# A change to a kernel

A Trainium2 kernel in raw Bass for eight cores. Each change is traced through the code before it is run; then its result is given, and at the end why.

## The inputs

From the reference program:

~~~python
D_MODEL = 1024
BATCH = 4
SEQ = 4096
DEPTH = 1
D_PLE = 256
D_MIX = 2 * D_MODEL
D_SSM = D_MIX // 2
D_CONF = D_MIX - D_SSM
SSM_HEAD_DIM = 64
SSM_HEADS = D_SSM // SSM_HEAD_DIM
SSM_GROUPS = 2
SSM_HPG = SSM_HEADS // SSM_GROUPS
SSM_STATE = 128
SSM_CONV_K = 4
CHUNK = 128
CONF_K = 31
LN_EPS = 1e-5
RMS_EPS = 1e-5
COLS = (D_SSM,
        D_SSM,
        SSM_GROUPS * SSM_STATE,
        SSM_GROUPS * SSM_STATE,
        SSM_HEADS,
        2 * D_CONF,
        D_CONF)
D_IN_PROJ = sum(COLS)
SPLITS = tuple(int(s) for s in np.cumsum(COLS)[:-1])
DEEPNORM_ALPHA = (2.0 * DEPTH) ** 0.25
DEEPNORM_BETA = (8.0 * DEPTH) ** -0.25
def setup_inputs(seed: int = 0) -> dict:
    key = jax.random.key(seed)
    ks = jax.random.split(key, 26)
    nrm = jax.random.normal
    f32 = jnp.float32
    x = nrm(ks[0], (BATCH, SEQ, D_MODEL), f32)
    p = nrm(ks[1], (DEPTH, BATCH, SEQ, D_PLE), f32)
    ln_emb_g = 1.0 + 0.02 * nrm(ks[2], (D_MODEL,), f32)
    ln_emb_b = 0.02 * nrm(ks[3], (D_MODEL,), f32)
    w_in = nrm(ks[4], (DEPTH, D_MODEL, D_IN_PROJ), f32) * D_MODEL ** -0.5
    d_xbc = D_SSM + 2 * SSM_GROUPS * SSM_STATE
    ssm_conv_w = nrm(ks[5], (DEPTH, SSM_CONV_K, d_xbc), f32) * SSM_CONV_K ** -0.5
    ssm_conv_b = 0.02 * nrm(ks[6], (DEPTH, d_xbc), f32)
    dt0 = jnp.exp(jax.random.uniform(ks[7], (DEPTH, SSM_HEADS), f32, np.log(1e-3), np.log(1e-1)))
    dt_bias = dt0 + jnp.log(-jnp.expm1(-dt0))
    a_log = jnp.log(jax.random.uniform(ks[8], (DEPTH, SSM_HEADS), f32, 1.0, 16.0))
    d_skip = 1.0 + 0.1 * nrm(ks[9], (DEPTH, SSM_HEADS), f32)
    ssm_norm_g = 1.0 + 0.02 * nrm(ks[10], (DEPTH, D_SSM), f32)
    b_glu = 0.02 * nrm(ks[11], (DEPTH, 2 * D_CONF), f32)
    conf_conv_w = nrm(ks[12], (DEPTH, CONF_K, D_CONF), f32) * CONF_K ** -0.5
    conf_conv_b = 0.02 * nrm(ks[13], (DEPTH, D_CONF), f32)
    conf_ln_g = 1.0 + 0.02 * nrm(ks[14], (DEPTH, D_CONF), f32)
    conf_ln_b = 0.02 * nrm(ks[15], (DEPTH, D_CONF), f32)
    w_out = nrm(ks[16], (DEPTH, D_MIX, D_MODEL), f32) * (DEEPNORM_BETA * (2.0 / (D_MIX + D_MODEL)) ** 0.5)
    b_out = 0.02 * nrm(ks[17], (DEPTH, D_MODEL), f32)
    ln1_g = 1.0 + 0.02 * nrm(ks[18], (DEPTH, D_MODEL), f32)
    ln1_b = 0.02 * nrm(ks[19], (DEPTH, D_MODEL), f32)
    w_ple_gate = nrm(ks[20], (DEPTH, D_MODEL, D_MODEL), f32) * D_MODEL ** -0.5
    w_ple_proj = nrm(ks[21], (DEPTH, D_PLE, D_MODEL), f32) * (DEEPNORM_BETA * (2.0 / (D_PLE + D_MODEL)) ** 0.5)
    ln2_g = 1.0 + 0.02 * nrm(ks[22], (DEPTH, D_MODEL), f32)
    ln2_b = 0.02 * nrm(ks[23], (DEPTH, D_MODEL), f32)
    return {"x": x, "p": p, "ln_emb_g": ln_emb_g, "ln_emb_b": ln_emb_b, "w_in": w_in,
            "ssm_conv_w": ssm_conv_w, "ssm_conv_b": ssm_conv_b, "dt_bias": dt_bias,
            "a_log": a_log, "d_skip": d_skip, "ssm_norm_g": ssm_norm_g, "b_glu": b_glu,
            "conf_conv_w": conf_conv_w, "conf_conv_b": conf_conv_b, "conf_ln_g": conf_ln_g,
            "conf_ln_b": conf_ln_b, "w_out": w_out, "b_out": b_out, "ln1_g": ln1_g,
            "ln1_b": ln1_b, "w_ple_gate": w_ple_gate, "w_ple_proj": w_ple_proj,
            "ln2_g": ln2_g, "ln2_b": ln2_b}
~~~

## The kernel

This version passes the check below. Parts that the changes do not touch are left out, as marked.

~~~python
import numpy as np
from contextlib import ExitStack
import concourse.bass as bass
import concourse.mybir as mybir
from concourse.bass_utils import run_bass_kernel_spmd
F32 = mybir.dt.float32
BF16 = mybir.dt.bfloat16
I32 = mybir.dt.int32
AF = mybir.ActivationFunctionType
ALU = mybir.AluOpType
D_MODEL = 1024
SEQ = 4096
# ... lines 13 to 17 left out
LN_EPS = 1e-5
# ... lines 19 to 27 left out
    def mark(self, ins):
        ins.then_inc(self.sem, 1)
        self.n += 1
    def wait(self, eng):
        if self.n > 0:
            eng.wait_ge(self.sem, self.n)
def seed_rsqrt(e, ve, y, n):
    return e.tensor_scalar(out=y[:, 0:n].bitcast(I32), in0=ve[:, 0:n].bitcast(I32), scalar1=-0.5, scalar2=MAGIC, op0=ALU.mult,
                           op1=ALU.add)
def newton(e, tk, ve, y, tb, n):
    for it in range(2):
        tk.mark(e.tensor_tensor(out=tb[:, 0:n], in0=y[:, 0:n], in1=y[:, 0:n], op=ALU.mult))
        tk.wait(e)
        tk.mark(e.tensor_tensor(out=tb[:, 0:n], in0=tb[:, 0:n], in1=ve[:, 0:n], op=ALU.mult))
        tk.wait(e)
        tk.mark(e.tensor_scalar(out=tb[:, 0:n], in0=tb[:, 0:n], scalar1=-0.5, scalar2=1.5, op0=ALU.mult, op1=ALU.add))
        tk.wait(e)
        last = e.tensor_tensor(out=y[:, 0:n], in0=y[:, 0:n], in1=tb[:, 0:n], op=ALU.mult)
        if it == 0:
            tk.mark(last)
            tk.wait(e)
    return last
def newton_stt(e, tk, ve, y, tb, n):
    for it in range(2):
        tk.mark(e.tensor_tensor(out=tb[:, 0:n], in0=y[:, 0:n], in1=y[:, 0:n], op=ALU.mult))
        tk.wait(e)
        tk.mark(e.scalar_tensor_tensor(out=tb[:, 0:n], in0=tb[:, 0:n], scalar=-0.5, in1=ve[:, 0:n], op0=ALU.mult, op1=ALU.mult))
        tk.wait(e)
        last = e.scalar_tensor_tensor(out=y[:, 0:n], in0=tb[:, 0:n], scalar=1.5, in1=y[:, 0:n], op0=ALU.add, op1=ALU.mult)
        if it == 0:
            tk.mark(last)
            tk.wait(e)
    return last
class Shared:
    pass
def newsem(nc, sems, name):
    sems.append(nc.alloc_semaphore(name=name))
# ... lines 65 to 68 left out
def sb(nc, st, name, shape, dt, side=None):
    if side is None:
        return st.enter_context(nc.sbuf_tensor(name if name.endswith("_s") else name + "_s", list(shape), dt))
    return st.enter_context(nc.sbuf_tensor(name if name.endswith("_s") else name + "_s", list(shape), dt, side=side))
def hilo_rows(e, tk, dst, f1, hf, c0, n):
    tk.mark(e.tensor_copy(out=dst[0:1, c0:c0 + n], in_=f1[0:1, 0:n]))
    tk.mark(e.tensor_copy(out=dst[32:33, c0:c0 + n], in_=f1[32:33, 0:n]))
    tk.wait(e)
    tk.mark(e.tensor_copy(out=hf[32:33, 0:n], in_=dst[32:33, c0:c0 + n]))
    tk.wait(e)
    return e.tensor_tensor(out=dst[32:33, c0:c0 + n], in0=f1[32:33, 0:n], in1=hf[32:33, 0:n], op=ALU.subtract)
def phase_ssd(nc, g):
    st = ExitStack()
# ... lines 82 to 96 left out
    xn = [sb(nc, st, f"xn{j}", [128, 2, 1024], BF16) for j in range(2)]
    bst = [sb(nc, st, f"bst{j}", [128, 2, 6], F32) for j in range(2)]
    mv = [sb(nc, st, f"mv{j}", [128, 2, 2], F32) for j in range(3)]
# ... lines 100 to 106 stand in the diff
    xdt = [sb(nc, st, f"xdt{j}", [128, 1024], BF16) for j in range(2)]
    xdd = [sb(nc, st, f"xdd{j}", [128, 1024], BF16) for j in range(2)]
    B_tm = [sb(nc, st, f"B_tm{j}", [128, 256], BF16) for j in range(2)]
    cbm = [sb(nc, st, f"cbm{j}", [128, 256], F32) for j in range(2)]
    R = [sb(nc, st, f"R{j}", [51, 2048], BF16) for j in range(2)]
# ... lines 112 to 133 left out
    uh = dead[:, 2048:2304].rearrange("p (i f t) -> p i f t", i=8, f=4)
    sgh = dead[:, 2304:2368].bitcast(F32)
    def N(name):
        return newsem(nc, sems, "A_" + name)
    const_ld, xin_ld = N("const_ld"), [N(f"xin_ld{j}") for j in range(6)]
    wx_ld, wb_ld, wc_ld, wdt_ld, wz_ld = [N(f"wx_ld{j}") for j in range(4)], N("wb_ld"), N("wc_ld"), N("wdt_ld"), N("wz_ld")
    ident, konst, dg4, dDk, rk, abc_ok, dh_ok = N("ident"), N("konst"), N("dg4"), N("dDk"), N("rk"), N("abc_ok"), N("dh_ok")
    st_ok, rs_ok, xn_ok, lnT, hT_ok, hal_cp = N("st_ok"), N("rs_ok"), N("xn_ok"), N("lnT"), N("hT_ok"), N("hal_cp")
    pj, raw_ok, conv, xc_ok, zd, gz_ok = N("pj"), N("raw_ok"), N("conv"), N("xc_ok"), N("zd"), N("gz_ok")
    dtr, v_ok, e_ok, adt_ok, cum, exi_ok, ex_ok = N("dtr"), N("v_ok"), N("e_ok"), N("adt_ok"), N("cum"), N("exi_ok"), N("ex_ok")
    dec_ok, wpre_ok, chl, chl_ok = N("dec_ok"), N("wpre_ok"), N("chl"), N("chl_ok")
    t3_ok, t3_st, L_ld, R_ld = N("t3_ok"), N("t3_st"), N("L_ld"), [N("R_ld0"), N("R_ld1")]
    xT, bT, xdt_ok, xdd_ok, btm_ok, cbm_ok = N("xT"), N("bT"), N("xdt_ok"), N("xdd_ok"), N("btm_ok"), N("cbm_ok")
    seg, lq_ok, mt_ok, yoff, yo_ev, yd, yt_ok = N("seg"), N("lq_ok"), N("mt_ok"), N("yoff"), N("yo_ev"), N("yd"), N("yt_ok")
    snew, sdec, sadd, sbf_ok = N("snew"), N("sdec"), N("sadd"), N("sbf_ok")
# ... lines 149 to 155 stand in the diff
    def n0(q):
        return 10 * q if q <= 4 else 40 + 12 * (q - 4)
    T_AT = {1: 2, 3: 3, 5: 4, 7: 5, 9: 6, 11: 7, 14: 8, 17: 9, 20: 10, 23: 11, 30: 12, 33: 13, 40: 14, 43: 15}
# ... lines 159 to 163 left out
    def XC(q):
        return x_g if q == 2 else x_c[(q + 1) % 2] if q >= 3 else x_c[q]
# ... lines 166 to 173 left out
    def sp(e):
# ... lines 175 to 178 left out
        def load_R(c):
# ... lines 180 to 184 left out
            e.dma_start(out=R[c % 2][48:51, :].rearrange("r (h l) -> r h l", h=16),
# ... lines 186 to 199 left out
            e.dma_start(out=g.YS_d[:, :, mi * 128:(mi + 1) * 128], in_=ysT[c % 2][:, :, :]).then_inc(ys_st[c % 2], 16)
        def store_u(i):
# ... lines 202 to 208 stand in the diff
            load_x(i)
        load_L(4)
        load_R(16)
        load_R(17)
        for s in range(5, 9):
            for h in range(2):
# ... lines 215 to 220 left out
                if c0 >= 18:
                    store_ys(c0 - 2)
                    store_ys(c0 - 1)
# ... lines 224 to 239 stand in the diff
        tkp.mark(e.affine_select(out=g.identf[:, :], in_=g.identf[:, :], pattern=[[-1, 128]], compare_op=ALU.not_equal,
                                 fill=1.0, base=0, channel_multiplier=1))
        for j in range(4):
# ... lines 243 to 249 left out
        def ln_chain(r):
            e.wait_ge(st_ok, 2 * r + 2)
            y = g.rstd[:, 2 * r:2 * r + 2]
            m = mv[r % 3]
            tkp.mark(e.tensor_scalar_add(out=lve[:, :], in0=m[:, :, 1], scalar1=LN_EPS))
            tkp.mark(e.tensor_scalar_mul(out=lnm[:, :], in0=m[:, :, 0], scalar1=-1.0))
            tkp.wait(e)
            tkp.mark(seed_rsqrt(e, lve, y, 2))
            tkp.wait(e)
            tkp.mark(newton(e, tkp, lve, y, ltb, 2))
            tkp.wait(e)
            e.tensor_tensor(out=g.nmr[:, 2 * r:2 * r + 2], in0=lnm[:, :], in1=y, op=ALU.mult).then_inc(rs_ok, 1)
            e.wait_ge(rs_ok, r + 1)
# ... lines 263 to 302 left out
        e.tensor_scalar(out=NEGM[:, :, :], in0=U[:, :].unsqueeze(1).to_broadcast([128, 4, 128]), scalar1=30000.0, scalar2=-30000.0,
                        op0=ALU.mult, op1=ALU.add).then_inc(rk, 1)
        for j in range(2):
            tkp.mark(e.memset(R[j][:, :], 0.0))
            tkp.mark(e.memset(L[j][:, :, :], 1.0))
            for r in range(3):
                tkp.wait(e)
                ins = e.affine_select(out=R[j][:, :].rearrange("p (h l) -> p h l", h=16),
                                      in_=R[j][:, :].rearrange("p (h l) -> p h l", h=16), pattern=[[-1, 16], [0, 128]],
# ... lines 312 to 320 left out
        for s in range(5, 9):
            if s == 5:
                e.dma_start(out=g.taps[:, :, :], in_=g.c31s_d[:, :, :]).then_inc(g.tap_ld, 16)
                for t_, d_ in ((g.bga, g.bga_d), (g.bgb, g.bgb_d)):
                    e.dma_start(out=t_[:, :], in_=d_[:, :]).then_inc(g.tap_ld, 16)
                d32 = dfm32[:, :]
                tkp.mark(e.tensor_tensor(out=d32, in0=g.identf[:, 0:32], in1=g.identf[:, 32:64], op=ALU.add))
                tkp.wait(e)
                tkp.mark(e.tensor_tensor(out=d32, in0=d32, in1=g.identf[:, 64:96], op=ALU.add))
                tkp.wait(e)
                tkp.mark(e.tensor_tensor(out=d32, in0=d32, in1=g.identf[:, 96:128], op=ALU.add))
# ... lines 332 to 336 left out
            for h in range(2):
# ... lines 338 to 375 left out
                tkp.mark(e.tensor_scalar(out=rve[:, :], in0=ss[pr % 2][:, :], scalar1=1.0 / 512.0, scalar2=RMS_EPS,
                                         op0=ALU.mult, op1=ALU.add))
                tkp.wait(e)
                tkp.mark(seed_rsqrt(e, rve, y, 4))
                tkp.wait(e)
                newton(e, tkp, rve, y, rtb, 4).then_inc(rms_ok, 1)
# ... lines 382 to 393 left out
    def dve(e):
        def stats(i):
            e.wait_ge(xin_ld[i % 6], 16 * (i // 6 + 1))
            if i >= 6:
                e.wait_ge(rs_ok, i // 2 - 2)
            if i >= 2:
                e.wait_ge(st_ok, i - 1)
            for c in range(2):
                tkd.mark(e.bn_stats(out=bst[i % 2][:, c, :], in_=big[:, i % 6, c * 512:(c + 1) * 512]))
            tkd.wait(e)
            e.bn_aggr(out=mv[(i // 2) % 3][:, i % 2, :], in_=bst[i % 2][:, :, :]).then_inc(st_ok, 1)
        def hT_evac(r):
# ... lines 406 to 413 left out
            for k in range(8):
                ins = e.tensor_scalar(out=g.hT[:, q % 4, k, (r % 2) * 256:(r % 2) * 256 + 256].rearrange("p (a t) -> p a t", a=2),
                                      in0=src[:, :, k, :], scalar1=g.g0fm[:, k:k + 1], scalar2=g.b0fm[:, k:k + 1],
                                      op0=ALU.mult, op1=ALU.add)
# ... lines 418 to 439 left out
        def soft_a(src, n, c0):
            k = n // 16
            tkd.wait(e)
            tkd.mark(e.tensor_tensor(out=v3(v_[:, 0:n], k), in0=v3(src, k), in1=dtb[:, :].unsqueeze(1).to_broadcast([128, k, 16]),
                                     op=ALU.add))
# ... lines 445 to 496 left out
        def dt_b(q):
            e.wait_ge(e_ok, q - 2)
            if q >= 6:
                e.wait_ge(yd, 2 * 4 * (q - 5))
# ... lines 501 to 508 left out
        def xdt_ev(c):
            mi, q = c - 16, c // 4
            e.wait_ge(xT, c + 1)
            if mi >= 2:
                e.wait_ge(xdd_ok, min(c - 1, 31))
                e.wait_ge(yd, 2 * (mi - 1))
# ... lines 515 to 525 left out
        def mt(c, qq):
# ... lines 527 to 529 left out
            if qq == 0:
                e.wait_ge(cbm_ok, mi + 1)
                if mi >= 2:
                    e.wait_ge(yd, 2 * (mi - 1))
# ... lines 534 to 549 left out
        def yd_add(c):
            mi = c - 16
            for gg in range(2):
                e.wait_ge(yd, 2 * mi + gg + 1)
                e.wait_ge(yo_ev, 2 * mi + gg + 1)
                sl = slice(gg * 512, (gg + 1) * 512)
                e.tensor_tensor(out=yt[c % 2][:, sl], in0=yt[c % 2][:, sl], in1=g.PS[6 + gg][:, :],
                                op=ALU.add).then_inc(yt_ok, 1)
        def s_add(c):
            mi = c - 16
            e.wait_ge(sdec, mi + 1)
            for gg in range(2):
                e.wait_ge(snew, 32 + 2 * mi + gg + 1)
                sl = slice(gg * 512, (gg + 1) * 512)
                e.tensor_tensor(out=S[:, sl], in0=S[:, sl], in1=g.PS[4 + gg][:, :], op=ALU.add).then_inc(sadd, 1)
        def glu(i):
# ... lines 566 to 573 left out
            if i >= 2:
                e.wait_ge(u_st[i % 2], 16 * (i // 2))
            e.scalar_tensor_tensor(out=u_fm[i % 2], in0=g.PS[1][:, :].rearrange("p (t f) -> p f t", f=4), scalar=g.bga[:, i:i + 1],
                                   in1=sgA.rearrange("p (t f) -> p f t", f=4), op0=ALU.add, op1=ALU.mult).then_inc(u_ok, 1)
        def halo_glu(i):
            e.wait_ge(sgh_ok, i + 1)
            if i > 0:
                e.wait_ge(uh_ok, i)
# ... lines 582 to 586 left out
            e.tensor_scalar_mul(out=uh[:, i, :, :], in0=sgh.rearrange("p (t f) -> p f t", f=4),
                                scalar1=g.flag[:, 0:1]).then_inc(uh_ok, 1)
# ... lines 589 to 594 left out
        tkd.mark(e.tensor_copy(out=dhi_b[:, :], in_=dfm[:, :]))
# ... lines 596 to 600 left out
        tkd.mark(e.tensor_scalar_mul(out=abc[:, :], in0=abc[:, :], scalar1=-1.0))
# ... lines 602 to 714 left out
        tkd.mark(e.tensor_scalar(out=rve[:, :], in0=ss[1][:, :], scalar1=1.0 / 512.0, scalar2=RMS_EPS, op0=ALU.mult, op1=ALU.add))
# ... lines 716 to 718 left out
        newton_stt(e, tkd, rve, y, rtb, 4).then_inc(rms_ok, 1)
# ... lines 720 to 727 left out
    def act(e):
        def xn_ev(r):
            for i in (2 * r, 2 * r + 1):
                e.wait_ge(rs_ok, r + 1)
# ... lines 732 to 748 left out
        def silu(n):
            q, m = tile_of(n)
            e.wait_ge(conv, n + 1)
            if q >= 3:
                if q < 6:
                    e.wait_ge(bT, (4, 8, 16)[q - 3])
                else:
                    e.wait_ge(yd, 2 * 4 * (q - 5))
# ... lines 757 to 765 left out
        def btm(c):
# ... lines 767 to 769 left out
            e.activation(out=B_tm[c % 2][:, :], in_=g.psb(3)[:, 0:256], func=AF.Copy).then_inc(btm_ok, 1)
# ... lines 771 to 817 left out
        def tanh_h(i):
            e.wait_ge(hb, i + 1)
            e.activation(out=g.PS[3][:, 384:416], in_=g.PS[3][:, 384:416], func=AF.Tanh, bias=g.bgb[:, i:i + 1],
                         scale=0.5).then_inc(sgh_ok, 1)
        e.dma_start(out=c4w[:, :, :], in_=g.c4w_d[:, :, :]).then_inc(const_ld, 16)
        for t_, d_ in ((g.g0fm, g.g0fm_d), (g.b0fm, g.b0fm_d), (c4b, g.c4b_d), (abc, g.alog_d), (dtb, g.dtb_d), (dfm, g.dfm_d),
                       (g.flag, g.flag_d)):
            e.dma_start(out=t_[:, :], in_=d_[:, :]).then_inc(const_ld, 16)
# ... lines 826 to 917 left out
    def pe(e):
# ... lines 919 to 992 left out
        def chunk_T(c):
# ... lines 994 to 1005 left out
            if c == 30:
                e.wait_ge(uh_ok, 3)
# ... lines 1008 to 1044 left out
        def y_diag(c):
# ... lines 1046 to 1053 left out
            for gg in range(2):
# ... lines 1055 to 1064 left out
                ins.then_inc(yd, 1)
# ... lines 1066 to 1073 left out
        def yn_T(c):
# ... lines 1075 to 1082 left out
            for ct in range(8):
                ins = e.transpose(out=g.psb(2)[:, ct * 128:(ct + 1) * 128], in_=yn[c % 2][:, ct * 128:(ct + 1) * 128],
# ... lines 1085 to 1092 left out
        def glu(i):
# ... lines 1094 to 1102 left out
            for bank, W, sem in ((0, g.W1, gb), (1, g.W2, ga)):
                if bank == 1 and i > 0:
                    e.wait_ge(u_ok, i)
                for k in range(8):
                    ins = e.matmul(g.PS[bank][:, :], lhsT=W[:, k, i * 128:(i + 1) * 128], rhs=g.hT[:, 0, k, :], start=(k == 0), stop=(k == 7))
                ins.then_inc(sem, 1)
            if i > 0:
                e.wait_ge(uh_ok, i)
# ... lines 1111 to 1260 left out
def phase_conf(nc, g):
    st = ExitStack()
    sems = []
    Wb, Wa = g.W1, g.W2
# ... lines 1265 to 1289 stand in the diff
    def tokens(q, psi):
        return g.hT[:, q, :, :].rearrange("p k (t f) -> p k f t", f=4)[:, :, psi, :]
    def sp(e):
        def store_u(qq, i):
            P = 8 * (qq - 1) + i
            e.wait_ge(u_ok, P + 1)
# ... lines 1296 to 1316 stand in the diff
            load_u(q + 1, 1)
    def w31_part(e, blk):
        e.tensor_tensor(out=W31[:, blk, :, :, :],
# ... lines 1320 to 1329 stand in the diff
            e.tensor_tensor(out=x[:, :], in0=x[:, :], in1=CL[:, :], op=ALU.add).then_inc(nb_ok, 1)
        for q in range(4):
            if q == 3:
                e.wait_ge(gb, 24)
                e.wait_ge(ga, 24)
                for j, W in enumerate((g.W1, g.W2)):
                    e.dma_start(out=W[:, :, :].rearrange("p a b -> p (a b)").rearrange("p (k n) -> p k n", k=16),
                                in_=g.w_out[:, j * 512:(j + 1) * 512].rearrange("(k p) n -> p k n", p=128)).then_inc(g.wo_ld[j], 16)
# ... lines 1338 to 1348 stand in the diff
            e.wait_ge(sg_ok, P + 1)
            if P > 0:
                e.wait_ge(u_ok, P)
            tkd.mark(e.tensor_scalar_add(out=sg[:, :], in0=g.PS[2 * (P % 2)][:, :], scalar1=1.0))
            tkd.wait(e)
            e.wait_ge(ga, P + 1)
            if P >= 2:
                e.wait_ge(u_st[P % 2], 16 * (P // 2))
            e.scalar_tensor_tensor(out=u_fm[P % 2][:, :, :], in0=g.PS[2 * (P % 2) + 1][:, :].rearrange("p (t f) -> p f t", f=4),
                                   scalar=bga[:, i:i + 1], in1=sg[:, :].rearrange("p (t f) -> p f t", f=4), op0=ALU.add,
                                   op1=ALU.mult).then_inc(u_ok, 1)
        def conv_ev(q, gI):
            G = 8 * q + gI
            e.wait_ge(cv, G + 1)
            if q > 0 and gI == 0:
                e.wait_ge(nr_ok, 4 * q)
            e.tensor_tensor(out=cvo[:, :, gI * 128:(gI + 1) * 128].rearrange("p s (b c) -> p b s c", c=32),
# ... lines 1366 to 1383 stand in the diff
            tkd.mark(e.tensor_scalar_add(out=ve[:, :], in0=mv[:, :, 1], scalar1=LN_EPS))
# ... lines 1385 to 1391 stand in the diff
        def gam(n):
            e.wait_ge(nr_ok, n + 1)
            e.tensor_tensor(out=nn[n % 2][:, :], in0=nn[n % 2][:, :], in1=CG[:, :], op=ALU.mult).then_inc(ng_ok, 1)
# ... lines 1395 to 1398 left out
        def part(gI):
            for blk in range(4 * gI, 4 * gI + 4):
                w31_part(e, blk)
        part(0)
        for i in range(4):
            glu(1, i)
            for gI in (2 * i, 2 * i + 1):
# ... lines 1406 to 1428 stand in the diff
            e.wait_ge(gb, P + 1)
            e.activation(out=g.PS[2 * (P % 2)][:, :], in_=g.PS[2 * (P % 2)][:, :], func=AF.Tanh, bias=bgb[:, i:i + 1],
                         scale=0.5).then_inc(sg_ok, 1)
        def norm(n):
            q, psi = n // 4, n % 4
            e.wait_ge(rs_ok, q + 1)
            if n >= 2:
                e.wait_ge(y_ok, n - 1)
            e.activation(out=nn[n % 2][:, :], in_=cvo[:, 3 - psi, :], func=AF.Identity, bias=ln[:, psi:psi + 1],
                         scale=lr[:, psi:psi + 1]).then_inc(nr_ok, 1)
        def silu_g(n, h):
            e.wait_ge(gt, 2 * n + h + 1)
            if n >= 2 and h == 0:
                e.wait_ge(yT, n - 1)
            e.activation(out=gy[n % 2][:, h * 512:(h + 1) * 512], in_=g.PS[6][:, :], func=AF.Silu).then_inc(g_ok, 1)
        def silu_n(n):
            e.wait_ge(nb_ok, n + 1)
            e.activation(out=nn[n % 2][:, :], in_=nn[n % 2][:, :], func=AF.Silu).then_inc(ns_ok, 1)
        def yc_ev(n):
            q, psi = n // 4, n % 4
            e.wait_ge(yT, n + 1)
            e.activation(out=tokens(q, psi), in_=g.psb(7)[:, :].rearrange("p (a b) -> p a b", a=8), func=AF.Copy).then_inc(yc_ok, 1)
        for q in range(4):
            for i in range(4):
                if q < 3:
# ... lines 1454 to 1472 stand in the diff
            if first and P >= 2:
                e.wait_ge(u_ok, P - 1)
            for k in range(8):
                ins = e.matmul(g.PS[bank][:, :], lhsT=W[:, k, i * 128:(i + 1) * 128], rhs=g.hT[:, qq, k, :], start=(k == 0), stop=(k == 7))
            ins.then_inc(sem, 1)
        def glu_b(qq, i):
            half(qq, i, Wb, 2 * (i % 2), True, gb)
        def glu_a(qq, i):
            half(qq, i, Wa, 2 * (i % 2) + 1, False, ga)
        def conv(q, gI):
            G = 8 * q + gI
            if gI % 4 == 0:
                e.wait_ge(ut_ld[gI // 4], 64 * (q + 1))
            if G >= 2:
                e.wait_ge(cv_ok, G - 1)
            if q == 0:
                e.wait_ge(w31_d, 4 * gI + 5)
            for b in range(4):
                blk = 4 * gI + b
                o = b * 128
                for j in range(8, 0, -1):
                    e.matmul(g.PS[4 + G % 2][:, o:o + 128], lhsT=ut[:, blk, j:j + 128],
                             rhs=W31[:, blk, j - 1, :, :].rearrange("p a b -> p (a b)"), start=(j == 8), stop=False)
                ins = e.matmul(g.PS[4 + G % 2][:, o:o + 128].rearrange("p (c s) -> p c s", s=4)[:, :, 2:4], lhsT=ut[:, blk, 0:128],
                               rhs=W0[:, blk, :, :].rearrange("p a b -> p (a b)"), start=False, stop=True)
            ins.then_inc(cv, 1)
        def gate(n, h):
            q, psi = n // 4, n % 4
# ... lines 1501 to 1504 left out
            x = tokens(q, psi)
# ... lines 1506 to 1508 left out
        def y_T(n):
            e.wait_ge(y_ok, n + 1)
            if n > 0:
                e.wait_ge(yc_ok, n)
            for k in range(8):
                ins = e.transpose(out=g.psb(7)[:, k * 128:(k + 1) * 128], in_=gy[n % 2][:, k * 128:(k + 1) * 128], identity=g.identb[:, :])
            ins.then_inc(yT, 1)
# ... lines 1516 to 1546 left out
def phase_out(nc, g):
    NP = NCH // 2
    st = ExitStack()
# ... lines 1550 to 1559 left out
    h1 = [sb(nc, st, f"h1{j}", [128, 1024], F32) for j in range(6)]
    h1b = [sb(nc, st, f"h1b{j}", [128, 1024], BF16) for j in range(2)]
    h1T = [sb(nc, st, f"h1T{j}", [128, 8, 128], BF16) for j in range(2)]
# ... lines 1563 to 1569 stand in the diff
                "n": [sb(nc, st, f"{n}n{j}", [128, 2], F32) for j in range(2)]}
    l1, l2 = lnset("l1"), lnset("l2")
    f1, f2, hf = h1[0], h1[1], h1[2]
    def N(name):
        return newsem(nc, sems, "C_" + name)
    const_ld, row_ld, g0_ld, x_ld, ys_ld = N("const_ld"), N("row_ld"), N("g0_ld"), [N(f"x_ld{j}") for j in range(6)], [N("ys_ld0"), N("ys_ld1")]
    wo_ld, wg_ld, wp_ld, p_ld = g.wo_ld, [N(f"wg_ld{j}") for j in range(2)], N("wp_ld"), N("p_ld")
    kon_p, kon_d, wsc = N("kon_p"), N("kon_d"), N("wsc")
    t0_ok, g0_ok, op, r_ok = N("t0_ok"), N("g0_ok"), N("op"), N("r_ok")
    rs1, n1_ok, g1_ok, b1_ok, hb_ok, hT, h1_ok = N("rs1"), N("n1_ok"), N("g1_ok"), N("b1_ok"), N("hb_ok"), N("hT"), N("h1_ok")
    gt, pl, sg_ok, ra, rb = N("gt"), N("pl"), N("sg_ok"), N("ra"), N("rb")
    rs2, o_ok, og, ob, out_st = N("rs2"), N("o_ok"), N("og"), N("ob"), [N(f"out_st{j}") for j in range(6)]
    g1_d, b1_d, og_d, ob_d = N("g1_d"), N("b1_d"), N("og_d"), N("ob_d")
    tkd = Tick(N("dve_chain"))
    def sp(e):
        def load_x(m):
            if m >= 6:
                e.wait_ge(n1_ok, m - 5)
# ... lines 1588 to 1598 left out
        for t_, d_ in ((f1[0:33, :], g.b0row_d), (f2[0:33, :], g.boutrow_d), (ngfm[:, :], g.ngfm_d)):
            e.dma_start(out=t_, in_=d_[:, :]).then_inc(row_ld, 16)
# ... lines 1601 to 1604 left out
        for t_, d_ in ((G1, g.g1bc_d), (B1, g.b1bc_d), (G2, g.g2bc_d), (B2, g.b2bc_d)):
            e.dma_start(out=t_[:, :], in_=d_[:, :]).then_inc(const_ld, 16)
# ... lines 1607 to 1618 left out
    def pool(e):
# ... lines 1620 to 1632 left out
        def scale_out(m):
            o = h1[m % 6]
            e.wait_ge(o_ok, m + 1)
            e.tensor_tensor(out=o[:, :], in0=o[:, :], in1=G2[:, :], op=ALU.mult).then_inc(og, 1)
            e.wait_ge(og, m + 1)
            e.tensor_tensor(out=o[:, :], in0=o[:, :], in1=B2[:, :], op=ALU.add).then_inc(ob, 1)
        def affine1(m):
            x = h1[m % 6]
            e.wait_ge(n1_ok, m + 1)
            e.tensor_tensor(out=x[:, :], in0=x[:, :], in1=G1[:, :], op=ALU.mult).then_inc(g1_ok, 1)
            e.wait_ge(g1_ok, m + 1 if m < NCH - 2 else m)
            e.tensor_tensor(out=x[:, :], in0=x[:, :], in1=B1[:, :], op=ALU.add).then_inc(b1_ok, 1)
# ... lines 1645 to 1659 left out
    def dve(e):
        def stats(x, s, m):
            tkd.wait(e)
            for c in range(2):
# ... lines 1664 to 1681 stand in the diff
            e.wait_ge(g0_ok, m + 1)
            e.tensor_tensor(out=xr[m % 6][:, sl], in0=xr[m % 6][:, sl], in1=g.PS[(2 * m + nb) % 3][:, :], op=ALU.add).then_inc(r_ok, 1)
        def stats1(m):
            e.wait_ge(r_ok, 2 * m + 2)
            stats(xr[m % 6], l1, m)
        def hT_ev(m):
# ... lines 1688 to 1690 left out
            e.tensor_copy(out=h1T[m % 2][:, :, :], in_=g.psb(3)[:, :].rearrange("p (a b) -> p a b", a=8)).then_inc(h1_ok, 1)
        def r2a(m, nb):
            e.wait_ge(sg_ok, 2 * m + nb + 1)
            e.wait_ge(pl, 2 * m + nb + 1)
            e.tensor_tensor(out=g.PS[6 + nb][:, :], in0=g.PS[6 + nb][:, :], in1=sg[nb][:, :], op=ALU.mult).then_inc(ra, 1)
        def r2b(m):
            for nb in range(2):
                sl = slice(nb * 512, (nb + 1) * 512)
                e.wait_ge(ra, 2 * m + nb + 1)
                if nb == 0:
                    e.wait_ge(hb_ok, m + 1)
                e.scalar_tensor_tensor(out=h1[m % 6][:, sl], in0=h1[m % 6][:, sl], scalar=ALPHA, in1=g.PS[6 + nb][:, :], op0=ALU.mult,
                                       op1=ALU.add).then_inc(rb, 1)
            e.wait_ge(rb, 2 * m + 2)
            stats(h1[m % 6], l2, m)
        def affine(m, count, first, a, b, sem_a, sem_b):
# ... lines 1707 to 1710 left out
            e.tensor_tensor(out=x[:, :], in0=x[:, :], in1=b[:, :], op=ALU.add).then_inc(sem_b, 1)
        e.wait_ge(row_ld, 48)
        e.wait_ge(kon_p, 2)
        tkd.mark(e.scalar_tensor_tensor(out=f1[0:33, :], in0=f1[0:33, :], scalar=ALPHA, in1=f2[0:33, :], op0=ALU.mult, op1=ALU.add))
# ... lines 1715 to 1724 left out
        for t in range(NP + 1):
# ... lines 1726 to 1734 left out
                r_add(b, 0)
            if t >= 1:
                hT_ev(q)
# ... lines 1738 to 1744 stand in the diff
                r2b(p)
            if t >= 1:
# ... lines 1747 to 1753 stand in the diff
        affine(NCH - 1, o_ok, NCH, G2, B2, og_d, ob_d)
    def act(e):
        def t0(m):
# ... lines 1757 to 1760 left out
        def n1(m):
            t = m // 2
            e.wait_ge(rs1, t + 1)
# ... lines 1764 to 1767 left out
            e.activation(out=h1[m % 6][:, :], in_=xr[m % 6][:, :], func=AF.Identity, bias=l1["n"][t % 2][:, m % 2:m % 2 + 1],
                         scale=l1["r"][t % 2][:, m % 2:m % 2 + 1]).then_inc(n1_ok, 1)
# ... lines 1770 to 1779 left out
        def o(m):
            t = m // 2
            e.wait_ge(rs2, t + 1)
            e.activation(out=h1[m % 6][:, :], in_=h1[m % 6][:, :], func=AF.Identity, bias=l2["n"][t % 2][:, m % 2:m % 2 + 1],
                         scale=l2["r"][t % 2][:, m % 2:m % 2 + 1]).then_inc(o_ok, 1)
        def sig(m, nb):
            e.wait_ge(gt, 2 * m + nb + 1)
            if m > 0:
                e.wait_ge(ra, 2 * (m - 1) + nb + 1)
            e.activation(out=sg[nb][:, :], in_=g.PS[4 + nb][:, :], func=AF.Sigmoid).then_inc(sg_ok, 1)
# ... lines 1790 to 1810 left out
    def pe(e):
        def out_mm(m, nb):
            n = 2 * m + nb
            t = m // 2
            if n < 2:
                e.wait_ge(wo_ld[nb], 16)
# ... lines 1817 to 1819 left out
            for kt in range(8):
                e.matmul(bk[:, :], lhsT=g.hT[:, m // 4, kt, (m % 4) * 128:(m % 4 + 1) * 128], rhs=Wo[nb][:, 8 + kt, :], start=(kt == 0),
                         stop=False)
            if nb == 0 and m % 2 == 0:
                e.wait_ge(ys_ld[t % 2], 16 * (t // 2 + 1))
            if n < 2:
                e.wait_ge(wsc, 8 * (nb + 1))
            for kt in range(8):
                e.matmul(bk[:, :], lhsT=ys[t % 2][:, kt, (m % 2) * 128:(m % 2 + 1) * 128], rhs=Wo[nb][:, kt, :], start=False, stop=False)
            if n == 0:
                e.wait_ge(kon_d, 1)
                e.wait_ge(kon_p, 1)
            e.matmul(bk[:, :], lhsT=g.ones33[:, :], rhs=B0rows[:, nb * 512:(nb + 1) * 512], start=False, stop=True).then_inc(op, 1)
        def h_T(m):
# ... lines 1834 to 1839 stand in the diff
        def gate(m, nb):
            if m == 0:
                e.wait_ge(wg_ld[nb], 16)
            if nb == 0:
                e.wait_ge(h1_ok, m + 1)
            if m > 0:
                e.wait_ge(sg_ok, 2 * (m - 1) + nb + 1)
            for k in range(8):
                ins = e.matmul(g.PS[4 + nb][:, :], lhsT=h1T[m % 2][:, k, :], rhs=Wg[nb][:, k, :], start=(k == 0), stop=(k == 7))
            ins.then_inc(gt, 1)
        def ple(m, nb):
            if m == 0:
                e.wait_ge(wp_ld, 16)
# ... lines 1853 to 1858 stand in the diff
            ins.then_inc(pl, 1)
        for t in range(NP + 1):
# ... lines 1861 to 1884 left out
def build():
    nc = bass.Bass("TRN2", target_bir_lowering=False)
    g = Shared()
    def din(name, shape):
        return nc.dram_tensor(name, list(shape), F32, kind="ExternalInput").ap()
# ... lines 1890 to 1904 left out
    g.cbbc_d, g.cgbc_d, g.clbc_d = din("cbbc", [128, 1024]), din("cgbc", [128, 1024]), din("clbc", [128, 1024])
# ... lines 1906 to 1910 left out
    g.U_d = nc.dram_tensor("U_dram", [4, 1024, 520], BF16, kind="Internal").ap()
    with ExitStack() as st:
        g.st = st
        g.PSt = st.enter_context(nc.psum_tensor("bank", [128, 8, 512], F32))
        g.PS = [g.PSt[:, i, :] for i in range(8)]
        def psb(i):
            return g.PSt[:, i, :].bitcast(BF16)
        g.psb = psb
        R = "right"
        g.identf = sb(nc, st, "identf", [128, 128], F32, R)
        g.identb = sb(nc, st, "identb", [128, 128], BF16, R)
        g.ones33 = sb(nc, st, "ones33", [33, 128], BF16, R)
        g.flag = sb(nc, st, "flag_s", [128, 1], F32, R)
        g.g0fm = sb(nc, st, "g0fm_s", [128, 8], F32, R)
        g.b0fm = sb(nc, st, "b0fm_s", [128, 8], F32, R)
        g.rstd = sb(nc, st, "rstd", [128, 32], F32, R)
        g.nmr = sb(nc, st, "nmr", [128, 32], F32, R)
        g.hTh = sb(nc, st, "hTh", [128, 8, 32], BF16, R)
# ... lines 1929 to 1934 stand in the diff
        g.tap_ld, g.d32_ok = nc.alloc_semaphore(name="tap_ld"), nc.alloc_semaphore(name="d32_ok")
        g.wb_ld = [nc.alloc_semaphore(name=f"wglub_ld{j}") for j in range(2)]
        g.wa_ld = [nc.alloc_semaphore(name=f"wglua_ld{j}") for j in range(2)]
        g.wo_ld = [nc.alloc_semaphore(name=f"wo_ld{j}") for j in range(2)]
# ... lines 1939 to 2009 left out
~~~

## The check

Each version is built for the chip and then run in the instruction-level simulator with its race detector on. The run must end, and the outputs must be finite and agree with the reference within bounds. A version can fail by a data race, a semaphore race, a deadlock, NaN or inf, wrong values, a read of memory that it has not written, or a refusal by the build. The simulator fills memory that was never written with NaN and refuses most reads of bytes that still belong to an earlier tile.

## Change 1, to the kernel above

~~~diff
--- before.py
+++ after.py
@@ -100,7 +100,7 @@
     lve, ltb, lnm = (sb(nc, st, "lve", [128, 2], F32), sb(nc, st, "ltb", [128, 2], F32), sb(nc, st, "lnm", [128, 2], F32))
     raw = [sb(nc, st, f"raw{j}", [128, 515], BF16) for j in range(3)]
     hal = [sb(nc, st, f"hal{j}", [128, 12, 3], BF16) for j in range(2)]
-    x_c = [sb(nc, st, f"x_c{j}", [128, 12, 512], BF16) for j in range(2)]
+    x_c = [sb(nc, st, "x_c0", [128, 12, 512], BF16), g.xq]
     gzb = sb(nc, st, "gz", [128, 6, 1024], BF16)
     gz = [gzb[:, j, :] for j in range(6)]
     x_g = gzb[:, :, :].rearrange("p a b -> p (a b)").rearrange("p (m t) -> p m t", m=12)
@@ -149,7 +149,7 @@
     ytg, ss_ok, rms_ok, yn_ok, ynT, ys_ok, ys_st = N("ytg"), N("ss_ok"), N("rms_ok"), N("yn_ok"), N("ynT"), N("ys_ok"), [N("ys_st0"), N("ys_st1")]
     yn_last = N("yn_last")
     gb, ga, hb, sg_ok, s1_ok, u_ok, u_st = N("gb"), N("ga"), N("hb"), N("sg_ok"), N("s1_ok"), N("u_ok"), [N("u_st0"), N("u_st1")]
-    sgh_ok, uh_ok, uh_st = N("sgh_ok"), N("uh_ok"), N("uh_st")
+    sgh_ok, uh_ok, uh_st = N("sgh_ok"), N("uh_ok"), [N("uh_st0"), N("uh_st1")]
     tkd, tkp, tka = Tick(N("dve_chain")), Tick(N("pool_chain")), Tick(N("act_chain"))
     NCONST = 7
     hal_at = {}
@@ -202,7 +202,15 @@
             e.wait_ge(u_ok, i + 1)
             e.dma_start(out=g.U_d[:, i * 128:(i + 1) * 128, 8:136].rearrange("f c t -> c f t"), in_=u_fm[i % 2]).then_inc(u_st[i % 2], 16)
             e.wait_ge(uh_ok, i + 1)
-            e.dma_start(out=g.U_d[:, i * 128:(i + 1) * 128, 0:8].rearrange("f c t -> c f t"), in_=uh[:, i, :, :]).then_inc(uh_st, 16)
+            e.dma_start(out=g.U_d[:, i * 128:(i + 1) * 128, 0:8].rearrange("f c t -> c f t"), in_=uh[:, i, :, :]).then_inc(uh_st[i // 4], 16)
+        def load_u(h):
+            e.wait_ge(yd, 24)
+            for j in range(2):
+                e.wait_ge(u_st[j], 32 * (h + 1))
+            e.wait_ge(uh_st[h], 64)
+            for f in range(4):
+                e.dma_start(out=g.ut[f * 32:(f + 1) * 32, 16 * h:16 * h + 16, :],
+                            in_=g.U_d[f, h * 512:(h + 1) * 512, 0:136].rearrange("(b c) t -> c b t", c=32)).then_inc(g.ut_ld[h], 16)
         for i in range(4):
             load_x(i)
         for i in range(4, 32):
@@ -224,16 +232,18 @@
                 if s == 8:
                     for i in range(3 * h + 1, 5 * h + 3):
                         store_u(i)
+                        if i == 4:
+                            load_u(0)
                 if h == 1 and s < 8:
                     load_L(s)
                     load_R(c0 + 2)
                     load_R(c0 + 3)
+        load_u(1)
         store_ys(30)
         store_ys(31)
         for j in range(2):
             e.wait_ge(ys_st[j], 16 * 8)
             e.wait_ge(u_st[j], 16 * 4)
-        e.wait_ge(uh_st, 16 * 8)
     def pool(e):
         tkp.mark(e.memset(g.identf[:, :], 0.0))
         tkp.wait(e)
@@ -1265,25 +1275,25 @@
     Wcg = sb(nc, st, "Wcg", [128, 8, 1024], BF16)
     W31 = sb(nc, st, "W31", [128, 32, 8, 32, 4], BF16)
     W0 = sb(nc, st, "W0", [128, 32, 32, 2], BF16)
-    ut = sb(nc, st, "ut", [128, 32, 136], BF16)
+    ut = g.ut
     cvo = sb(nc, st, "cvo", [128, 4, 1024], F32)
     nn = [sb(nc, st, f"nn{j}", [128, 1024], F32) for j in range(2)]
     u_fm = [sb(nc, st, f"u_fm{j}", [128, 4, 128], BF16) for j in range(2)]
-    sg = sb(nc, st, "sg", [128, 512], F32)
+    sg = g.xq[:, :, :].rearrange("p a b -> p (a b)")[:, 4352:5376].bitcast(F32)
     gy = [sb(nc, st, f"gy{j}", [128, 1024], BF16) for j in range(2)]
     CB, CG, CL = (sb(nc, st, n, [128, 1024], F32) for n in ("CB", "CG", "CL"))
     bga, bgb = g.bga, g.bgb
-    bst = [sb(nc, st, f"bstB{j}", [128, 2, 6], F32) for j in range(2)]
+    bst = [sb(nc, st, f"bstB{j}", [128, 2, 6], F32) for j in range(4)]
     mv = sb(nc, st, "mvB", [128, 4, 2], F32)
     ve, tb = sb(nc, st, "veB", [128, 4], F32), sb(nc, st, "tbB", [128, 4], F32)
     lr, ln = sb(nc, st, "lrB", [128, 4], F32), sb(nc, st, "lnB", [128, 4], F32)
     def N(name):
         return newsem(nc, sems, "B_" + name)
-    bc_ld = N("bc_ld")
+    cb_ld, bc_ld = N("cb_ld"), N("bc_ld")
     wg_ld = [N(f"wg_ld{j}") for j in range(2)]
     w31_d = N("w31_d")
     gb, ga, sg_ok, u_ok, u_st = N("gb"), N("ga"), N("sg_ok"), N("u_ok"), [N("u_st0"), N("u_st1")]
-    ut_ld, cv, cv_ok, rs_ok, nr_ok = [N("ut_ld0"), N("ut_ld1")], N("cv"), N("cv_ok"), N("rs_ok"), N("nr_ok")
+    ut_ld, cv, cv_ok, rs_ok, nr_ok = g.ut_ld, N("cv"), N("cv_ok"), N("rs_ok"), N("nr_ok")
     ng_ok, nb_ok, ns_ok, y_ok, yT, yc_ok = N("ng_ok"), N("nb_ok"), N("ns_ok"), N("y_ok"), N("yT"), N("yc_ok")
     gt, g_ok = N("gt"), N("g_ok")
     tkd, tkp, tka = Tick(N("dve_chain")), Tick(N("pool_chain")), Tick(N("act_chain"))
@@ -1296,21 +1306,20 @@
             e.dma_start(out=g.U_d[:, i * 128:(i + 1) * 128, 8 + 128 * qq:136 + 128 * qq].rearrange("f c t -> c f t"),
                         in_=u_fm[P % 2][:, :, :]).then_inc(u_st[P % 2], 16)
         def load_u(qq, h):
-            if qq > 0:
-                for j in range(2):
-                    e.wait_ge(u_st[j], 16 * (4 * (qq - 1) + 2 * h + 2))
-                e.wait_ge(cv, 8 * (qq - 1) + 4 * h + 4)
+            for j in range(2):
+                e.wait_ge(u_st[j], 16 * (4 * (qq - 1) + 2 * h + 2))
+            e.wait_ge(cv, 8 * (qq - 1) + 4 * h + 4)
             for f in range(4):
                 e.dma_start(out=ut[f * 32:(f + 1) * 32, 16 * h:16 * h + 16, :],
                             in_=g.U_d[f, h * 512:(h + 1) * 512, 128 * qq:128 * qq + 136].rearrange("(b c) t -> c b t", c=32)
                             ).then_inc(ut_ld[h], 16)
-        load_u(0, 0)
-        load_u(0, 1)
-        for t_, d_ in ((CB, g.cbbc_d), (CG, g.cgbc_d), (CL, g.clbc_d)):
-            e.dma_start(out=t_[:, :], in_=d_[:, :]).then_inc(bc_ld, 16)
+        e.dma_start(out=CB[:, :], in_=g.cbbc_d[:, :]).then_inc(cb_ld, 16)
         for q in range(3):
             for i in range(4):
                 store_u(q + 1, i)
+                if q == 0 and i == 0:
+                    for t_, d_ in ((CG, g.cgbc_d), (CL, g.clbc_d)):
+                        e.dma_start(out=t_[:, :], in_=d_[:, :]).then_inc(bc_ld, 16)
             load_u(q + 1, 0)
             for i in range(4, 8):
                 store_u(q + 1, i)
@@ -1320,10 +1329,11 @@
                         in0=g.taps[:, blk, 4:36].rearrange("p (j s) -> p j s", s=4).unsqueeze(2).to_broadcast([128, 8, 32, 4]),
                         in1=g.d32x[:, :, :].unsqueeze(1).to_broadcast([128, 8, 32, 4]), op=ALU.mult).then_inc(w31_d, 1)
     def pool(e):
+        e.wait_ge(cv, 1)
         for j in range(2):
             e.dma_start(out=Wcg[:, :, j * 512:(j + 1) * 512],
                         in_=g.w_in[:, 4624 + j * 512:5136 + j * 512].rearrange("(k p) n -> p k n", p=128)).then_inc(wg_ld[j], 16)
-        e.wait_ge(bc_ld, 48)
+        e.wait_ge(bc_ld, 32)
         def beta(n):
             x = nn[n % 2]
             e.wait_ge(ng_ok, n + 1)
@@ -1338,11 +1348,11 @@
             beta(4 * q)
             for psi in range(4):
                 n = 4 * q + psi
-                if psi < 3:
-                    beta(n + 1)
                 e.wait_ge(ns_ok, n + 1)
                 e.wait_ge(g_ok, 2 * n + 2)
                 e.tensor_tensor(out=gy[n % 2][:, :], in0=gy[n % 2][:, :], in1=nn[n % 2][:, :], op=ALU.mult).then_inc(y_ok, 1)
+                if psi < 3:
+                    beta(n + 1)
     def dve(e):
         def glu(qq, i):
             P = 8 * (qq - 1) + i
@@ -1366,18 +1376,21 @@
                             in0=g.PS[4 + G % 2][:, :].rearrange("p (b c s) -> p b s c", b=4, s=4),
                             in1=CB[:, gI * 128:(gI + 1) * 128].rearrange("p (b c) -> p b c", c=32).unsqueeze(2).to_broadcast([128, 4, 4, 32]),
                             op=ALU.add).then_inc(cv_ok, 1)
-        def stats(q):
-            e.wait_ge(cv_ok, 8 * (q + 1))
+        def half_stats(q, psi, c):
+            e.wait_ge(cv_ok, 8 * q + 4 * c + 4)
             if q > 0:
                 e.wait_ge(rs_ok, q)
+            tkd.mark(e.bn_stats(out=bst[psi][:, c, :], in_=cvo[:, 3 - psi, c * 512:(c + 1) * 512]))
+        def conv_stats(q, gI):
+            conv_ev(q, gI)
+            if gI >= 4:
+                half_stats(q, gI - 4, 0)
+        def stats(q):
             for psi in range(4):
-                sp_ = 3 - psi
-                if psi >= 2:
-                    tkd.wait(e)
-                for c in range(2):
-                    tkd.mark(e.bn_stats(out=bst[psi % 2][:, c, :], in_=cvo[:, sp_, c * 512:(c + 1) * 512]))
-                tkd.wait(e)
-                tkd.mark(e.bn_aggr(out=mv[:, psi, :], in_=bst[psi % 2][:, :, :]))
+                half_stats(q, psi, 1)
+            tkd.wait(e)
+            for psi in range(4):
+                tkd.mark(e.bn_aggr(out=mv[:, psi, :], in_=bst[psi][:, :, :]))
             tkd.wait(e)
             if q > 0:
                 e.wait_ge(nr_ok, 4 * q)
@@ -1385,7 +1398,7 @@
             tkd.wait(e)
             tkd.mark(seed_rsqrt(e, ve, lr, 4))
             tkd.wait(e)
-            tkd.mark(newton(e, tkd, ve, lr, tb, 4))
+            tkd.mark(newton_stt(e, tkd, ve, lr, tb, 4))
             tkd.wait(e)
             e.scalar_tensor_tensor(out=ln[:, :], in0=mv[:, :, 0], scalar=-1.0, in1=lr[:, :], op0=ALU.mult,
                                    op1=ALU.mult).then_inc(rs_ok, 1)
@@ -1406,23 +1419,28 @@
                 if gI < 7:
                     part(gI + 1)
                 if gI == 0:
-                    e.wait_ge(bc_ld, 48)
-                conv_ev(0, gI)
+                    e.wait_ge(cb_ld, 16)
+                conv_stats(0, gI)
         for q in range(4):
             if q > 0:
                 for i in range(4):
-                    conv_ev(q, 2 * i)
+                    conv_stats(q, 2 * i)
                     if q < 3:
                         glu(q + 1, i)
-                    conv_ev(q, 2 * i + 1)
+                    conv_stats(q, 2 * i + 1)
             stats(q)
-            gam(4 * q)
             for i in range(4):
                 n = 4 * q + i
                 if q < 3:
                     glu(q + 1, 4 + i)
-                if i < 3:
-                    gam(n + 1)
+                if n == 0:
+                    e.wait_ge(bc_ld, 32)
+                gam(n)
+                if q == 3 and i > 0:
+                    e.wait_ge(yT, n)
+                    e.tensor_copy(out=tokens(q, i - 1), in_=g.psb(7)[:, :].rearrange("p (a b) -> p a b", a=8)).then_inc(yc_ok, 1)
+        e.wait_ge(yT, 16)
+        e.tensor_copy(out=tokens(3, 3), in_=g.psb(7)[:, :].rearrange("p (a b) -> p a b", a=8)).then_inc(yc_ok, 1)
     def act(e):
         def sig_b(qq, i):
             P = 8 * (qq - 1) + i
@@ -1454,19 +1472,18 @@
                     sig_b(q + 1, i)
                 if q > 0 and i == 0:
                     yc_ev(4 * q - 1)
-            norm(4 * q)
             for i in range(4):
                 n = 4 * q + i
                 if q < 3:
                     sig_b(q + 1, 4 + i)
                 silu_g(n, 0)
-                silu_n(n)
+                if i > 0:
+                    silu_n(n - 1)
                 silu_g(n, 1)
-                if i < 3:
-                    norm(n + 1)
-                if i > 0:
+                norm(n)
+                if i > 0 and q < 3:
                     yc_ev(n - 1)
-        yc_ev(15)
+            silu_n(4 * q + 3)
     def pe(e):
         def half(qq, i, W, bank, first, sem):
             P = 8 * (qq - 1) + i
@@ -1563,7 +1580,7 @@
     sg = [sb(nc, st, f"sgC{j}", [128, 512], F32) for j in range(2)]
     bst = [sb(nc, st, f"bstC{j}", [128, 2, 6], F32) for j in range(2)]
     def lnset(n):
-        return {"mv": [sb(nc, st, f"{n}mv{j}", [128, 2, 2], F32) for j in range(2)], "ve": sb(nc, st, n + "ve", [128, 2], F32),
+        return {"mv": [sb(nc, st, f"{n}mv{j}", [128, 2, 2], F32) for j in range(2)],
                 "tb": sb(nc, st, n + "tb", [128, 2], F32),
                 "nm": sb(nc, st, n + "nm", [128, 2], F32),
                 "r": [sb(nc, st, f"{n}r{j}", [128, 2], F32) for j in range(2)],
@@ -1664,18 +1681,28 @@
                 tkd.mark(e.bn_stats(out=bst[m % 2][:, c, :], in_=x[:, c * 512:(c + 1) * 512]))
             tkd.wait(e)
             tkd.mark(e.bn_aggr(out=s["mv"][(m // 2) % 2][:, m % 2, :], in_=bst[m % 2][:, :, :]))
-        def chain(s, t, normed, done):
-            y, n, mv = s["r"][t % 2], s["n"][t % 2], s["mv"][t % 2]
+        def chain(s, t, normed, done, bank):
+            y, n, mv = s["r"][t % 2][:, :], s["n"][t % 2], s["mv"][t % 2]
+            ve, yp = (g.PS[bank][:, 2 * j:2 * j + 2] for j in range(2))
+            tb = s["tb"][:, :]
             if t >= 2:
                 e.wait_ge(normed, 2 * (t - 1))
             tkd.wait(e)
-            tkd.mark(e.tensor_scalar_add(out=s["ve"][:, :], in0=mv[:, :, 1], scalar1=LN_EPS))
-            tkd.wait(e)
-            tkd.mark(seed_rsqrt(e, s["ve"], y, 2))
-            tkd.wait(e)
-            tkd.mark(newton_stt(e, tkd, s["ve"], y, s["tb"], 2))
-            tkd.wait(e)
-            e.scalar_tensor_tensor(out=n[:, :], in0=mv[:, :, 0], scalar=-1.0, in1=y[:, :], op0=ALU.mult, op1=ALU.mult).then_inc(done, 1)
+            tkd.mark(e.tensor_scalar_add(out=ve, in0=mv[:, :, 1], scalar1=LN_EPS))
+            tkd.wait(e)
+            tkd.mark(seed_rsqrt(e, ve, y, 2))
+            for it in range(2):
+                tkd.wait(e)
+                tkd.mark(e.tensor_copy(out=yp, in_=y))
+                tkd.wait(e)
+                tkd.mark(e.tensor_tensor(out=tb, in0=y, in1=yp, op=ALU.mult))
+                tkd.wait(e)
+                tkd.mark(e.scalar_tensor_tensor(out=tb, in0=tb, scalar=-0.5, in1=ve, op0=ALU.mult, op1=ALU.mult))
+                tkd.wait(e)
+                tkd.mark(e.scalar_tensor_tensor(out=y if it == 0 else yp, in0=tb, scalar=1.5, in1=yp, op0=ALU.add, op1=ALU.mult))
+            tkd.wait(e)
+            tkd.mark(e.tensor_copy(out=y, in_=yp))
+            e.scalar_tensor_tensor(out=n[:, :], in0=mv[:, :, 0], scalar=-1.0, in1=yp, op0=ALU.mult, op1=ALU.mult).then_inc(done, 1)
         def r_add(m, nb):
             sl = slice(nb * 512, (nb + 1) * 512)
             e.wait_ge(op, 2 * m + nb + 1)
@@ -1738,7 +1765,7 @@
             if t < NP:
                 r_add(b, 1)
                 stats1(b)
-                chain(l1, t, n1_ok, rs1)
+                chain(l1, t, n1_ok, rs1, 3)
             if t >= 1:
                 r2a(p, 0)
                 r2a(p, 1)
@@ -1747,7 +1774,7 @@
                 r2a(q, 0)
                 r2a(q, 1)
                 r2b(q)
-                chain(l2, t - 1, o_ok, rs2)
+                chain(l2, t - 1, o_ok, rs2, 7)
             if t == NP - 1:
                 e.wait_ge(const_ld, 64)
                 affine(a, n1_ok, a + 1, G1, B1, g1_d, b1_d)
@@ -1834,6 +1861,8 @@
             e.wait_ge(hb_ok, m + 1)
             if m > 0:
                 e.wait_ge(h1_ok, m)
+            if m % 2 == 0:
+                e.wait_ge(rs1, m // 2 + 1)
             for k in range(8):
                 ins = e.transpose(out=g.psb(3)[:, k * 128:(k + 1) * 128], in_=h1b[m % 2][:, k * 128:(k + 1) * 128], identity=g.identb[:, :])
             ins.then_inc(hT, 1)
@@ -1853,6 +1882,8 @@
                 e.wait_ge(p_ld, 16)
             else:
                 e.wait_ge(rb, 2 * (m - 1) + nb + 1)
+                if nb == 1 and m % 2 == 0:
+                    e.wait_ge(rs2, m // 2)
             for k in range(2):
                 ins = e.matmul(g.PS[6 + nb][:, :], lhsT=pT[:, k, m * 128:(m + 1) * 128], rhs=Wp[:, k, nb * 512:(nb + 1) * 512],
                                start=(k == 0), stop=(k == 1))
@@ -1929,6 +1960,9 @@
         g.hT = sb(nc, st, "hT", [128, 4, 8, 512], BF16, R)
         g.W1 = sb(nc, st, "W1", [128, 8, 1024], BF16, R)
         g.W2 = sb(nc, st, "W2", [128, 8, 1024], BF16, R)
+        g.xq = sb(nc, st, "xq", [128, 12, 512], BF16, R)
+        g.ut = g.xq[:, :, :].rearrange("p a b -> p (a b)")[:, 0:4352].rearrange("p (b t) -> p b t", b=32)
+        g.ut_ld = [nc.alloc_semaphore(name=f"ut_ld{j}") for j in range(2)]
         g.taps = sb(nc, st, "taps", [128, 32, 36], BF16, R)
         g.d32x = sb(nc, st, "d32x", [128, 32, 4], BF16, R)
         g.bga, g.bgb = sb(nc, st, "bga", [128, 8], F32, R), sb(nc, st, "bgb", [128, 8], F32, R)
~~~

### Trace

1. Inventory in diff order.
 - Phase A: `x_c[1]` becomes `g.xq`; `uh_st` splits in two; new `load_u(h)` fills `g.ut` (elements 0:4352 of `xq`) from `U_d` and increments `g.ut_ld[h]`; the last `uh_st` wait goes.
 - Phase B: `ut` and `sg` become views of `xq`; four `bst`; `cb_ld` split from `bc_ld`; the first two `load_u` go; pool waits `cv` before loading `Wcg`; `beta`, `gam`, `norm`, `silu_n` shift; statistics split in halves; `newton_stt` on `lr`; last four bank 7 evacuations move to DVE.
 - Phase C: `chain` keeps `ve` and `yp` in banks 3 and 7; `h_T` and `ple` gain `rs1` and `rs2` waits.
 - Build: `xq` allocated on the right, and the `ut_ld` semaphores allocated.

2. Does phase B still fit? Right side in bytes: 1024 (identities, ones) + 324 (flag, g0fm, b0fm, rstd, nmr) + 512 (hTh) + 32768 + 16384 + 16384 + 12288 + 2304 + 256 + 64 = 82308. Left: Wcg 16384, W31 65536, W0 4096, cvo 16384, nn 8192, u_fm 2048, gy 4096, CB/CG/CL 12288, bst 192, small tiles 96: 129312. Sum 211620. The Trainium skill gives about 208 KiB usable, 212992. Padding the small tiles to 32 bytes adds under 200. About 1.2 KB remain, so it fits. Phase A only moves 12288 bytes from left to right. Phase C gains the 12288 of `xq`, less the two `ve` tiles; its full list is left out, so no total is formed.

3. Is `x_c[1]` finished when `ut` lands? `XC(q)` gives `x_c[(q + 1) % 2]`: q=4 and 6 use `x_c[1]`, q=5 and 7 use `x_c[0]`. The last user is q=6, chunks 24 to 27, mi 8 to 11. `y_diag` increments `yd` twice a chunk, so chunk 27 ends at 24, exactly `e.wait_ge(yd, 24)`. It is the rule `silu` uses for reuse, `2 * 4 * (q - 5)`, advanced to q=8. Where `dead` (holding `uh` and `sgh`) lies is left out; the printed lines do not put it in `x_c[1]`.

4. Do the U stores complete before they are read back? `load_u(0)` follows `store_u(4)`. `u_st[0]` then has issues i=0,2,4 and is awaited at 32. Could i=4 fill in for i=2? `glu(4)` on DVE itself waits `u_st[0]` at 16*2=32 before `u_ok` 5, and the store waits `u_ok` 5; so 32 was reached from i=0 and 2 alone. `u_st[1]` has only i=1 and 3. `uh_st[0]` gets i=0..3, so 64 is full; i=4 goes to `uh_st[1]`. For `load_u(1)`: 64, 64 and 64, all full. That also replaces the removed wait of 128. Columns 0:8 and 8:136 cover 0:136, so nothing unwritten is read.

5. `ut_ld` crosses the phase. Four DMAs give 64; `conv` waits `64 * (q + 1)`. The q=1 load waits `cv` 4 (h=0) or 8 (h=1), which PE reaches only after its own `ut_ld` wait at 64, so loads do not mix. Phase B stores start at column 136, disjoint from a load still in flight. `sg` at elements 4352:5376 is 512 fp32 at byte 8704, aligned and outside `ut`.

6. Constants. `CB` is read by `conv_ev` after `cb_ld` 16. `CG` is read after `bc_ld` 32 at n=0, `CL` after pool's `bc_ld` 32. SP issues those two after `u_ok` 1, from `glu(1, 0)`, which needs neither. Pool's `cv` 1 needs `conv(0, 0)`, which needs no `Wcg`. No cycle.

7. Half statistics. At gI=4..7 DVE reads columns 0:512 of slices 3..0; these come from gI=0..3, awaited by `cv_ok` 8q+4. The second halves wait 8q+8. Each psi owns its `bst`, then `tkd.wait(e)` precedes the four `bn_aggr`. For q>0 `rs_ok` q shows that the earlier `bst` and `mv` readers ended. `cvo` is rewritten only after `nr_ok` 4q. `newton_stt` computes the same recurrence with waits between dependent steps.

8. Can the reordered ACT, DVE and pool block? n=0: `silu_g(0,0)`, `silu_g(0,1)`, `norm(0)`; DVE `gam(0)`; pool `beta(0)`. n=1: `silu_g(1,0)`, then `silu_n(0)` on `nb_ok` 1, satisfied; pool multiplies gy[0], then `beta(1)`, which needs `norm(1)` and that does not need gy[0]. n=2: `norm(2)` waits `y_ok` 1, available. End of q: `silu_n(4q+3)` needs `beta(4q+3)`, following gy(4q+2), whose `silu_n` was already issued. The loop advances provided that PE issues `y_T(n-1)` after `gate(n, 0)`; the PE loop is left out. The printed `yc_ev(n - 1)` in iteration n fits that order without proving it.

9. Last evacuations. At n=13 DVE waits `yT` 13, from `y_T(12)`, and writes `tokens(3, 0)`; the tail waits 16. ACT gives `yc_ok` 1 to 12 (`yc_ev(11)` is in q=3), DVE 13 to 16. `y_T(12)` needs `yc_ok` 12, so DVE's thirteenth increment cannot precede ACT's twelfth. PE's gate reads of those tokens precede through `g_ok`, `y_ok` and `yT`.

10. `chain` operands. The Trainium skill says that VectorE takes at most one tensor input from PSUM. `tb = y * yp`: one. `tb * -0.5 * ve`: one. `(tb + 1.5) * yp`: one. The last op has SBUF `mv` and PSUM `yp`: one. PSUM writes are fp32, legal. Iteration 0 writes y, iteration 1 copies it to `yp` and finishes there, so r = yp and n = -mean*yp: the old values.

11. `tensor_copy(out=y, in_=yp)` has only a `tkd` mark, while ACT waits `rs1`. Can `n1` read an old y? `done` sits on the next DVE instruction. VectorE's queue is strict FIFO in the skill; that alone does not state completion order. The skill's stale-read warning concerns a following DVE op with no semaphore, whereas here ACT reads after a later DVE op's completion increment. `hT_ev`-style writes do not settle this, but `tkd` cumulatively orders the next chain. It remains a small risk, not a demonstrated race.

12. Bank 3: before chain t DVE has run `hT_ev(2t-1)`, so earlier transposes ended; `h_T(2t)` waits `rs1` t+1, and `h_T(2t+1)` waits `h1_ok`. Bank 7: chain t-1 follows `r2b(2t-1)`; `ple(2t, 1)` waits `rs2` m//2 = t. At t=1, `ple(2,1)` waits `rs2` 1, given by chain 0. After `rb` 4t DVE needs only statistics and the older `o_ok` 2(t-2), so no visible cycle arises. `h_T`'s `rs1` already lay behind `hb_ok` through `n1`.

13. Forecast: no certain fault on the printed lines. The riskiest new access is the `ut` load into live `x_c[1]`, closed by `e.wait_ge(yd, 24)`. Residual risks are the unseen PE order, the place of `dead`, and the unwaited copy of y. A pass is expected.

Verdict before the run: it passes the check (chance of passing: 75 in 100).

### Result

The version passed the check. It also gave the right result on a Trainium2 chip.

## Why change 1 passed

A near version failed with a semaphore race:

~~~text
SemaphoreRace: SP (I-243) waits for semaphore $196 A_uh_st >= 64, which can be met by SP (I-231) (incremented it to 64) and also by SP (I-239) (incremented it to 80): on hardware the wait may pass after either.
~~~

From that version to this one:

~~~diff
--- before.py
+++ after.py
@@ -150,5 +150,5 @@
     yn_last = N("yn_last")
     gb, ga, hb, sg_ok, s1_ok, u_ok, u_st = N("gb"), N("ga"), N("hb"), N("sg_ok"), N("s1_ok"), N("u_ok"), [N("u_st0"), N("u_st1")]
-    sgh_ok, uh_ok, uh_st = N("sgh_ok"), N("uh_ok"), N("uh_st")
+    sgh_ok, uh_ok, uh_st = N("sgh_ok"), N("uh_ok"), [N("uh_st0"), N("uh_st1")]
     tkd, tkp, tka = Tick(N("dve_chain")), Tick(N("pool_chain")), Tick(N("act_chain"))
     NCONST = 7
@@ -203,10 +203,10 @@
             e.dma_start(out=g.U_d[:, i * 128:(i + 1) * 128, 8:136].rearrange("f c t -> c f t"), in_=u_fm[i % 2]).then_inc(u_st[i % 2], 16)
             e.wait_ge(uh_ok, i + 1)
-            e.dma_start(out=g.U_d[:, i * 128:(i + 1) * 128, 0:8].rearrange("f c t -> c f t"), in_=uh[:, i, :, :]).then_inc(uh_st, 16)
+            e.dma_start(out=g.U_d[:, i * 128:(i + 1) * 128, 0:8].rearrange("f c t -> c f t"), in_=uh[:, i, :, :]).then_inc(uh_st[i // 4], 16)
         def load_u(h):
             e.wait_ge(yd, 24)
             for j in range(2):
                 e.wait_ge(u_st[j], 32 * (h + 1))
-            e.wait_ge(uh_st, 64 * (h + 1))
+            e.wait_ge(uh_st[h], 64)
             for f in range(4):
                 e.dma_start(out=g.ut[f * 32:(f + 1) * 32, 16 * h:16 * h + 16, :],
@@ -245,5 +245,4 @@
             e.wait_ge(ys_st[j], 16 * 8)
             e.wait_ge(u_st[j], 16 * 4)
-        e.wait_ge(uh_st, 16 * 8)
     def pool(e):
         tkp.mark(e.memset(g.identf[:, :], 0.0))
~~~

The place most easily broken is the first half's reload of U. `load_u(0)` reads from `U_d` what `store_u(0)` to `store_u(3)` wrote, but it is called after `store_u(4)`, under `if i == 4:`.

On one `uh_st`, five stores have then been issued, 80 in all. A wait for 64 needs only four of them, so store 4 could stand in for an unfinished earlier one. The message names this pair: I-231 brings `A_uh_st` to 64 and I-239 brings it to 80, while I-243 waits for 64.

This version increments `uh_st[i // 4]`. Stores 0 to 3 alone feed `uh_st[0]` and 4 to 7 feed `uh_st[1]`, so each `e.wait_ge(uh_st[h], 64)` needs all four of its stores. The two waits also cover the removed final wait of 128.

The rule comes from the message and also from the Trainium skill's DMA page: DMAs in flight that share a semaphore can fill each other's count.

`u_st[0]` also has three stores by then and is awaited at 32. It is safe because `glu(4)` waits `16 * (i // 2)` = 32 before it raises `u_ok` to 5, and store 4 waits for that. The halo stores had no such wait between them, as far as is printed.

The trace in hindsight. Step 4 decided the case: it asked whether store 4 can fill in for an earlier store, closed that for `u_st` through `glu(4)` and for the halo through `uh_st[1]`, the exact fault of the near version. Recounted: 32 and 32, then 64 and 64, with 64 per halo half.

Steps 3, 8 and 12 rested on left-out lines: the place of `dead`, the PE loop, and how `hb_ok` follows `n1`. Step 2 formed no total for phase C. The pass settles that the build fits and that the checker found no race or deadlock there. Step 11's copy, ordered before `done` only by queue position, was likewise accepted; the chip run gave a right result, which is one observation and no guarantee.

To carry over. When a wait for part of a DMA stream is placed after a later DMA of that stream has been issued, check that the later one cannot supply the count: it needs its own semaphore, or must itself be ordered after the increments that the wait counts.
